# A change to a kernel

A Trainium2 kernel in raw Bass for eight cores. Each change is traced through the code before it is run; then its result is given, and at the end why.

## The inputs

From the reference program:

~~~python
D_MODEL = 1024
BATCH = 1
SEQ = 1024
DEPTH = 1
CHUNK = 64
CONV_DIM = 512
CONV_GROUPS = 8
CONV_WIDTH = 31
N_HEADS = 8
N_KV_HEADS = 2
HEAD_DIM = 64
GQA = N_HEADS // N_KV_HEADS
Q_DIM = N_HEADS * HEAD_DIM
KV_DIM = N_KV_HEADS * HEAD_DIM
MIX_DIM = CONV_DIM + Q_DIM
IN_DIM = 2 * CONV_DIM + Q_DIM + 2 * KV_DIM
WINDOW = 128
WINDOW_CHUNKS = WINDOW // CHUNK
BAND = WINDOW_CHUNKS * CHUNK
D_FF = 2816
N_SUB = 3
RES_WEIGHTS = (0.5, 1.0, 0.5)
EPS = 1e-6
NEG_INF = -1e30
kernel_name = "hymba_conformer_swa_sink_alibi_macaron"
_drawn_inputs = setup_inputs
def setup_inputs(seed: int = 0) -> dict:
    key = jax.random.key(seed)
    ks = jax.random.split(key, 20)
    f32 = jnp.float32
    def nrm(k, shape, fan_in):
        return jax.random.normal(k, shape, f32) * (fan_in ** -0.5)
    return {
        "x": jax.random.normal(ks[0], (BATCH, SEQ, D_MODEL), f32),
        "c": jax.random.normal(ks[1], (BATCH, D_MODEL), f32),
        "ada_w": nrm(ks[2], (DEPTH, D_MODEL, 3 * N_SUB * D_MODEL), D_MODEL),
        "ada_b": 0.01 * jax.random.normal(ks[3], (DEPTH, 3 * N_SUB * D_MODEL), f32),
        "norm_pre": 1.0 + 0.01 * jax.random.normal(ks[4], (DEPTH, N_SUB, D_MODEL), f32),
        "norm_post": 1.0 + 0.01 * jax.random.normal(ks[5], (DEPTH, N_SUB, D_MODEL), f32),
        "ffn1_w_gate": nrm(ks[6], (DEPTH, D_MODEL, D_FF), D_MODEL),
        "ffn1_w_up": nrm(ks[7], (DEPTH, D_MODEL, D_FF), D_MODEL),
        "ffn1_w_down": nrm(ks[8], (DEPTH, D_FF, D_MODEL), D_FF),
        "ffn2_w_gate": nrm(ks[9], (DEPTH, D_MODEL, D_FF), D_MODEL),
        "ffn2_w_up": nrm(ks[10], (DEPTH, D_MODEL, D_FF), D_MODEL),
        "ffn2_w_down": nrm(ks[11], (DEPTH, D_FF, D_MODEL), D_FF),
        "mix_w_in": nrm(ks[12], (DEPTH, D_MODEL, IN_DIM), D_MODEL),
        "conv_w": nrm(ks[13], (DEPTH, CONV_WIDTH, 1, CONV_DIM), CONV_WIDTH),
        "conv_b": 0.01 * jax.random.normal(ks[14], (DEPTH, CONV_DIM), f32),
        "conv_ln_g": 1.0 + 0.01 * jax.random.normal(ks[15], (DEPTH, CONV_DIM), f32),
        "conv_ln_b": 0.01 * jax.random.normal(ks[16], (DEPTH, CONV_DIM), f32),
        "attn_sinks": jax.random.normal(ks[17], (DEPTH, N_HEADS), f32),
        "mix_w_out": nrm(ks[18], (DEPTH, MIX_DIM, D_MODEL), MIX_DIM),
    }
def setup_inputs(seed=0):
    import zlib
    import numpy as np
    out = dict(_drawn_inputs(seed))
    spreads = {}
    factors = {'ada_b': 4.024,
     'norm_pre': 7.872,
     'norm_post': 8.0,
     'conv_b': 64.0,
     'conv_ln_g': 64.0,
     'conv_ln_b': 64.0,
     'attn_sinks': 8.0}
    for name, (base, spread) in spreads.items():
        noise = np.random.default_rng([zlib.crc32(name.encode()), seed]).standard_normal(out[name].shape)
        drawn = base * np.exp(spread * noise) if base else spread * noise
        out[name] = __import__('jax').numpy.asarray(drawn.astype(out[name].dtype))
    for name, factor in factors.items():
        out[name] = (out[name] * factor).astype(out[name].dtype)
    return out
~~~

## The kernel

This version passes the check below. Parts that the changes do not touch are left out, as marked.

~~~python
import numpy as np
import concourse.bass as bass
import concourse.mybir as mybir
from contextlib import ExitStack
from itertools import islice
from concourse.bass_utils import run_bass_kernel_spmd
F32, F32R = mybir.dt.float32, mybir.dt.float32r
ALU, ACT, AX = mybir.AluOpType, mybir.ActivationFunctionType, mybir.AxisListType
N_CORES = 8
P = 128
SEQ, D = 1024, 1024
KT = D // P
OWN = SEQ // N_CORES
CH = 64
HALO = CH
# ... lines 16 to 18 left out
CONV, TAPS = 512, 31
CT = CONV // P
NH, HD = 8, 64
EPS = 1e-6
# ... lines 23 to 28 left out
TOK = (HALO + OWN, HALO + OWN, OWN)
ADAB, NPRE, NPOST = 0, NM * KT, NM * KT + 3 * KT
TAPC = NPOST + 3 * KT
CONVB = TAPC + TAPS * CT
LNG, LNB, SINK = CONVB + CT, CONVB + 2 * CT, CONVB + 3 * CT
# ... lines 34 to 42 stand in the diff
PAIR = 2 * P
def ada_blocks(*mods):
# ... lines 45 to 58 left out
LATE = ADA2[4:6]
# ... lines 60 to 62 left out
CONV_DVE, CONV_PE = (0, 1, 2), (3,)
# ... lines 64 to 66 left out
GROUPS = [GATE1, ADA2[2:4] + ADA2[6:8], GATE_2]
# ... lines 68 to 81 left out
HALVED = (("gu", 0), ("gu", 1))
EARLY = ("g2", 1, 0)
# ... lines 84 to 89 stand in the diff
        if b in IN_PLACE:
            continue
        if b[:2] == ("dn", 0):
# ... lines 93 to 98 stand in the diff
        held[slot].append(b)
        oldest.remove(slot)
        oldest.append(slot)
    return home
HOME = raw_homes()
def build_program():
    nc = bass.Bass("TRN2", target_bir_lowering=False)
    def ext(name, shape, kind="ExternalInput"):
        return nc.dram_tensor(name, shape, F32, kind=kind).ap()
# ... lines 108 to 115 left out
    def sb(name, shape, dt=F32):
        return ctx.enter_context(nc.sbuf_tensor(name, shape, dt))
    def sem(name):
        return ctx.enter_context(nc.semaphore(name))
    with ctx:
        with nc.sbuf_tensor("landed", [P, WS, BLK], F32) as landed_lo:
# ... lines 122 to 125 left out
        h = sb("h", [P, KT * 2 * TOK[0]], F32R)
        act = sb("act", [P, 2 * 4 * P], F32R)
        x_own, x_halo = sb("x_own_sb", [P, D]), sb("x_halo_sb", [P, D])
# ... lines 129 to 135 stand in the diff
        gate_b = sb("gate_b", [P, D])
        pT = xn
        silu_c = sb("silu_c", [P, D])
# ... lines 139 to 149 left out
        xh = x_halo[:, 0:D // 2]
        u_buf = x_halo[:, 0:CT * (HALO + OWN)].rearrange("p (c t) -> p c t", c=CT)
# ... lines 152 to 161 left out
        ident, ones, fold = sb("ident", [P, P]), sb("ones", [P, P]), sb("fold", [P, P])
        cols = sb("cols_sb", [P, NCOLS])
        modacc, modcol = sb("modacc", [P, NM, KT]), sb("modcol", [P, NM, KT])
        r_x, r_y = sb("r_x", [P, 2]), sb("r_y", [P, 2])
# ... lines 166 to 172 stand in the diff
        MX, NEGM, DIFF, SUMS, ES, DEN, RDEN = range(7)
        pgu = ctx.enter_context(nc.psum_tensor("pgu", [P, 4 * 512], F32))
        py = ctx.enter_context(nc.psum_tensor("py", [P, D], F32))
        ph = ctx.enter_context(nc.psum_tensor("ph", [P, D], F32))
        def bank(n):
            return pgu[:, n * 512:(n + 1) * 512]
        def h_view(s):
            return h[:, 0:KT * 2 * TOK[s]].rearrange("p (k c) -> p k c", k=KT)
        T = TOK[0]
# ... lines 182 to 188 left out
        mix_c = ybuf[:, 512:1024].rearrange("p (k c) -> p k c", k=CT)
        mix_a = hf_buf[:, 0:512].rearrange("p (k c) -> p k c", k=CT)
# ... lines 191 to 193 left out
        sink_col, valid = cols[:, SINK:SINK + NH], cols[:, VALID:VALID + 1]
# ... lines 195 to 200 left out
        c_in, cols_in, x_in, xh_in = sem("c_in"), sem("cols_in"), sem("x_in"), sem("xh_in")
        y_out = sem("y_out")
        const_r, dist_r, iota_r, lnh_r = sem("const_r"), sem("dist_r"), sem("iota_r"), sem("lnh_r")
        c_mm, thc_r, silu_r = sem("c_mm"), sem("thc_r"), sem("silu_r")
        thcol_r, silucol_r = sem("thcol_r"), sem("silucol_r")
        row_mm, row_r, col_mm, grp_r = sem("row_mm"), sem("row_r"), sem("col_mm"), sem("grp_r")
        ada_used, mods_r = sem("ada_used"), sem("mods_r")
        hi_r, lo_r = sem("hi_r"), sem("lo_r")
        ssq_r, ssqh_r, xhat_r, xhath_r = sem("ssq_r"), sem("ssqh_r"), sem("xhat_r"), sem("xhath_r")
        t_mm, h_hi_r, h_lo_r = sem("t_mm"), sem("h_hi_r"), sem("h_lo_r")
        to_mm, th_mm, h2a_r, h2v_r = sem("to_mm"), sem("th_mm"), sem("h2a_r"), sem("h2v_r")
        gate_mm, up_mm, g2_mm, down_mm = sem("gate_mm"), sem("up_mm"), sem("g2_mm"), sem("down_mm")
        halo_mm, py_mm = sem("halo_mm"), sem("py_mm")
        act1_hi_r, act1_lo_r = sem("act1_hi_r"), sem("act1_lo_r")
        half_r, mean0_r = sem("half_r"), sem("mean0_r")
# ... lines 216 to 219 left out
        gdiag_r, gb_mm, gb_r = sem("gdiag_r"), sem("gb_mm"), sem("gb_r")
        hsq_r, hs_mm, gh_r, fold_r = sem("hsq_r"), sem("hs_mm"), sem("gh_r"), sem("fold_r")
        x1_r, x1h_r = sem("x1_r"), sem("x1h_r")
        proj_mm, kvq_r = sem("proj_mm"), sem("kvq_r")
        pth_r, u_r = sem("pth_r"), sem("u_r")
        tapd_r, tapp_r, tap_mm = sem("tapd_r"), sem("tapp_r"), sem("tap_mm")
        conv_v, conv_a = sem("conv_v"), sem("conv_a")
# ... lines 227 to 229 left out
        o_hi_r, laf_r = sem("o_hi_r"), sem("laf_r")
        mean_mm, cen_r, sq_r, var_mm = sem("mean_mm"), sem("cen_r"), sem("sq_r"), sem("var_mm")
        lroot_r, yn_r, lth_r, lf_r = sem("lroot_r"), sem("yn_r"), sem("lth_r"), sem("lf_r")
        out_mm = sem("out_mm")
        act_self, dve_self, pool_self = sem("act_self"), sem("dve_self"), sem("pool_self")
# ... lines 235 to 251 left out
        def raw_at(b):
            if b in IN_PLACE:
                return landed_lo[:, WN[b] % WS, :], early_in[WN[b] % WS], 16
            slot, turn, _ = HOME[b]
            return raw[:, slot, :], raw_in[slot], 16 * (turn + 1)
# ... lines 257 to 260 left out
        def own_bank(jj):
            return bank(jj)[:, 0:2 * OWN] if jj < 3 else ph[:, 0:2 * OWN]
# ... lines 263 to 266 left out
        def th_of(j):
            return (th, sg)[j % 2][:, 0:T]
# ... lines 269 to 277 left out
        def used(b):
# ... lines 279 to 289 left out
            return proj_mm, 2 * b[1] + 2
        def split_at(b):
            return WN[b] + 1 + min(WN[b] + 1, len(HALVED))
# ... lines 293 to 299 stand in the diff
        @block.sync
        def _(sp):
            sp.dma_start(c_row[:, :], c_d).then_inc(c_in, 16)
            sp.dma_start(cols[:, :], cols_d).then_inc(cols_in, 16)
            sp.dma_start(x_own[:, :], x_own_d).then_inc(x_in, 16)
            sp.dma_start(xh, x_halo_d).then_inc(xh_in, 16)
            sources = {"ada": lambda b: ada_d[b[1]], "gu": lambda b: gu_d[b[1]], "g2": lambda b: g2_d[b[1], b[2]],
                       "dn": lambda b: dn_d[b[1]][b[2]], "in": lambda b: in_d[b[1]], "out": lambda b: out_d[b[1]]}
            for b in STREAM:
# ... lines 309 to 313 left out
                elif old in PE_ADAS:
                    sp.wait_ge(row_mm, PE_ADAS.index(old) + 1)
                elif old[0] == "ada":
                    sp.wait_ge(ada_used, 2 * (DVE_ADAS.index(old) + 1))
                elif old[:2] == ("dn", 0) or old[0] in ("in", "out"):
                    sp.wait_ge(*used(old))
                else:
                    wait_split(sp, old)
                dst, landed, _ = raw_at(b)
# ... lines 323 to 329 stand in the diff
        def _(pool):
            one = Chain(pool, pool_self)
# ... lines 332 to 337 left out
            pool.affine_select(out=ident[:, :], in_=ident[:, :], compare_op=ALU.not_equal, fill=1.0,
                               base=0, pattern=[[-1, P]], channel_multiplier=1).then_inc(const_r, 1)
# ... lines 340 to 347 left out
            def tap_diags(first, end):
                for n in range(first, end):
                    if not POOL_DIAG[n]:
# ... lines 351 to 357 stand in the diff
            tap_diags(0, PE_TAPS)
        @block.scalar
        def _(a):
            one = Chain(a, act_self)
            act_fn = nc.scalar.activation
            def split_hi(b, first=0, end=BLK):
                src, landed, count = raw_at(b)
                a.wait_ge(landed, count)
# ... lines 366 to 368 left out
            def sum_sq(n):
                one(act_fn(sbuf_s[:, :], x_own[:, :], ACT.Square, accum_out=ssq[:, n, 0:1]))
                act_fn(root[:, n, 0:1], ssq[:, n, 0:1], ACT.Sqrt, bias=eps_col[:, :], scale=1.0 / D).then_inc(ssq_r, 1)
            def halo_sq(n, src):
                act_fn(act[:, 4 * P:8 * P], src, ACT.Square, accum_out=ssq[:, n, 1:2]).then_inc(hsq_r, 1)
            def halo_root(n):
                a.wait_ge(hs_mm, n + 1)
                act_fn(root[:, n, 1:2], halo_sum(n), ACT.Sqrt, bias=eps_col[:, :], scale=1.0 / D).then_inc(ssqh_r, 1)
            loads = iter(range(8))
            def first_copy(n):
# ... lines 379 to 381 left out
                act_fn(first_row[:, n % 2, :], first_at(n)[0], ACT.Copy).then_inc(row_r, 1)
            def first_group(half):
                a.wait_ge(row_mm, PE_ADAS.index(GROUPS[0][2 * half + 1]) + 1)
                act_fn(mod_rows[0][half], (ph[:, 512:1024], bank(3))[half], ACT.Copy).then_inc(grp_r, 1)
            def group_rows(g):
                a.wait_ge(row_mm, PE_ADAS.index(GROUPS[g][-1]) + 1)
                a.wait_ge(col_mm, ADA + g)
                act_fn(x_halo[:, :], (None, pgu, ph)[g][:, 0:PAIR * len(GROUPS[g])], ACT.Copy).then_inc(grp_r, 1)
# ... lines 390 to 409 stand in the diff
                n, T = 2 * s + jj, TOK[s]
                a.wait_ge(t_mm, n + 1)
                a.wait_ge(mods_r, mods_at(3 * s + 1, 2 * jj))
                if n >= 2:
                    a.wait_ge(h_lo_r, n - 1)
                for i in range(2):
                    j = 2 * jj + i
                    last = act_fn(hf[:, n % 2, i * T:(i + 1) * T], t_bank(s, jj)[:, i * T:(i + 1) * T], ACT.Identity,
                                  bias=modcol[:, 3 * s, j:j + 1], scale=amul[:, s, j:j + 1])
                one(last)
                act_fn(h_view(s)[:, 2 * jj:2 * jj + 2, 0:T],
# ... lines 421 to 433 stand in the diff
                last.then_inc(h2a_r, 1)
            def act1_hi(f):
                a.wait_ge(a_r, f + 1)
                act_fn(act1_split(f)[0], act1(f)[:, HALO:T], ACT.Copy).then_inc(act1_hi_r, 1)
# ... lines 438 to 467 left out
            def ffn2():
                for f in range(NU):
# ... lines 470 to 479 left out
                    act_fn(th[:, :], bank(f % 2)[:, 0:2 * P], ACT.Tanh, scale=0.5).then_inc(th2_r, 1)
                    if f == GATE2:
                        gate(2)
                load_table(ACT.Sqrt)
                act2_hi(NU - 1)
# ... lines 485 to 491 stand in the diff
                    for n in range(2):
                        at = slice(n * HALO, (n + 1) * HALO)
# ... lines 494 to 496 left out
                    halo_sq(1, ph[:, 0:512])
# ... lines 498 to 508 stand in the diff
            a.wait_ge(cols_in, 16)
# ... lines 510 to 516 stand in the diff
            h_hi(0, 0)
# ... lines 518 to 523 left out
            for half in range(2):
                split_hi(HALVED[1], half * D, (half + 1) * D)
            ffn1()
# ... lines 527 to 539 stand in the diff
                src = bank(ti % 4)[:, 0:T]
                if kind == "q":
                    last = act_fn(q_buf[:, :, j, :], src[:, HALO:T].rearrange("p (c t) -> p c t", c=2), ACT.Copy,
                                  scale=float(HD) ** -0.5)
                else:
                    last = act_fn((k_buf if kind == "k" else v_buf)[:, :], src, ACT.Copy)
                last.then_inc(kvq_r, 1)
# ... lines 547 to 555 left out
            def mixer_gate_diag():
                a.wait_ge(mods_r, mods_at(5))
# ... lines 558 to 560 left out
            def exps(kv):
                heads = slice(4 * kv, 4 * kv + 4)
                a.wait_ge(mx_r, kv + 1)
                for i in range(4 * kv, 4 * kv + 4):
# ... lines 565 to 572 stand in the diff
            mixer_gate_diag()
            gated(2)
            tap_diags(6, 12)
            gated(3)
# ... lines 577 to 586 stand in the diff
            act_fn(v_tok[:, :, :], bank(2)[:, 0:256].rearrange("p (c d) -> p c d", c=2), ACT.Copy).then_inc(vt_r, 1)
            exps(0)
            a.wait_ge(tap_mm, PE_TAPS)
            for n, ct in enumerate(CONV_PE):
# ... lines 591 to 604 stand in the diff
            a.wait_ge(var_mm, 1)
            act_fn(ln_root[:, :], ph[:, 640:768], ACT.Sqrt, bias=eps_col[:, :], scale=1.0 / CONV).then_inc(lroot_r, 1)
            load_table(ACT.Tanh)
            a.wait_ge(yn_r, 1)
            for ct in range(CT):
                last = act_fn(ybuf[:, 512 + P * ct:512 + P * (ct + 1)], cacc[:, ct, :], ACT.Tanh,
                              bias=lnb_col[:, ct:ct + 1], scale=lng_col[:, ct:ct + 1])
# ... lines 612 to 621 stand in the diff
        def _(dve):
            one = Chain(dve, dve_self)
            TTo, TS, STT = nc.vector.tensor_tensor, nc.vector.tensor_scalar, nc.vector.scalar_tensor_tensor
            def split_lo(b):
                dve.wait_ge(hi_r, split_at(b))
                hi, lo = split_of(b)
                TTo(lo, raw_at(b)[0], hi.bitcast(F32), ALU.subtract).then_inc(lo_r, 1)
# ... lines 629 to 633 left out
            def ada(b, r):
                src, landed, count = raw_at(b)
# ... lines 636 to 676 left out
            class InverseNorm:
# ... lines 678 to 694 left out
                def all(self):
                    self.middle()
                    self.end()
                    self.ready()
            def first_norms():
# ... lines 700 to 708 left out
                own_hat(0)
# ... lines 710 to 716 stand in the diff
            def h_full(s, jj):
                n, T = 2 * s + jj, TOK[s]
                dve.wait_ge(t_mm, n + 1)
                dve.wait_ge(mods_r, mods_at(3 * s + 1, 2 * jj))
                if n >= 2:
                    dve.wait_ge(h_lo_r, n - 1)
                for i in range(2):
                    j = 2 * jj + i
                    last = TS(hf[:, n % 2, i * T:(i + 1) * T], t_bank(s, jj)[:, i * T:(i + 1) * T],
                              amul[:, s, j:j + 1], modcol[:, 3 * s, j:j + 1], ALU.mult, ALU.add)
                one(last)
                input_at[n] = one.mark(nc.vector.tensor_copy(
                    h_view(s)[:, 2 * jj:2 * jj + 2, 0:T], hf[:, n % 2, 0:2 * T].rearrange("p (i t) -> p i t", i=2)))
            def h_lo(s, jj):
                n, T = 2 * s + jj, TOK[s]
                if INPUT_BY[s // 2][jj] == "V":
                    dve.wait_ge(dve_self, input_at[n])
                else:
                    dve.wait_ge(h_hi_r, "".join(INPUT_BY)[:n + 1].count("S"))
                hv = h_view(s)[:, 2 * jj:2 * jj + 2, :]
                TTo(hv[:, :, T:2 * T], hf[:, n % 2, 0:2 * T].rearrange("p (i t) -> p i t", i=2),
                    hv[:, :, 0:T].bitcast(F32), ALU.subtract).then_inc(h_lo_r, 1)
            def h_input(s, first=0):
                for jj in range(first, 4):
                    if jj < 3 and INPUT_BY[s // 2][jj + 1] == "V":
                        h_full(s, jj + 1)
                    h_lo(s, jj)
# ... lines 744 to 777 left out
            def ffn2():
                for f in range(NU):
# ... lines 780 to 790 left out
                    STT(sg[:, :], th[:, :], 1.0, gate_up[:, 0:2 * P], ALU.add, ALU.mult).then_inc(sg2_r, 1)
                    dve.wait_ge(sg2_r, f + 1)
                    if f:
# ... lines 794 to 838 stand in the diff
                last.then_inc(h2v_r, 1)
# ... lines 840 to 887 left out
            adas(ADA1[NF - 1])
# ... lines 889 to 897 stand in the diff
            def conv_tap(ct, tap):
                src = u_buf[:, ct, HALO - TAPS + 1 + tap:HALO - TAPS + 1 + tap + OWN]
                to = (cacc[:, ct, :], codd[:, :])[tap % 2]
                wt = tap_col[:, tap, ct:ct + 1]
                if tap == 0:
                    dve.wait_ge(u_r, ct + 1)
                if tap < 2:
                    if tap == 1 and ct != CONV_DVE[0]:
                        dve.wait_ge(conv_v, CONV_DVE.index(ct))
# ... lines 907 to 910 left out
                chain[tap % 2] = one.mark(ins)
                if tap == TAPS - 1:
# ... lines 913 to 922 stand in the diff
                    conv_tap(ct, tap)
# ... lines 924 to 937 left out
            def weights(kv):
                heads = slice(4 * kv, 4 * kv + 4)
                dve.wait_ge(p_r, kv + 1)
                one(TTo(sm[:, DEN, heads], sm[:, SUMS, heads], sm[:, ES, heads], ALU.add))
                one(nc.vector.reciprocal(sm[:, RDEN, heads], sm[:, DEN, heads]))
                for i in range(4 * kv, 4 * kv + 4):
                    last = TS(s_view[:, i, :], s_view[:, i, :], sm[:, RDEN, i:i + 1], None, ALU.mult)
                last.then_inc(pn_r, 1)
# ... lines 946 to 969 stand in the diff
            one(TTo(ln_var[:, :], ln_var[:, :], ln_r[:, :], ALU.mult))
            one(TTo(ln_var[:, :], ln_var[:, :], ln_r[:, :], ALU.mult))
# ... lines 972 to 981 left out
            dve.wait_ge(lth_r, 1)
# ... lines 983 to 994 stand in the diff
        def _(pe):
            mm = nc.tensor.matmul
            def turn_halo(dst, s, j):
                rows = slice(j // 4 * HALO, (j // 4 + 1) * HALO)
# ... lines 999 to 1006 stand in the diff
                        last.then_inc(t_mm, 1)
                if s == 0:
                    pe.wait_ge(xhath_r, 1)
                    for j in range(KT):
                        last = turn_halo(t_bank(s, j // 2)[:, j % 2 * T:j % 2 * T + HALO], 0, j)
# ... lines 1012 to 1021 stand in the diff
                        last.then_inc(to_mm, 1)
            def halo_transposes():
                pe.wait_ge(xhath_r, 2)
                for j in range(KT):
                    last = turn_halo(halo_bank(j // 4)[:, j % 4 * HALO:(j % 4 + 1) * HALO], 1, j)
                    if j % 4 == 3:
                        last.then_inc(th_mm, 1)
            def keep_busy(dst, count):
                for _ in range(count):
                    mm(dst[:, 0:2 * P], ident[:, :], dist[:, :, :].rearrange("p c k -> p (c k)"), start=True, stop=True)
            def halo_total(n):
                pe.wait_ge(fold_r, 2)
                pe.wait_ge(hsq_r, n + 1)
                mm(halo_sum(n), fold[:, :], ssq[:, n, 1:2], start=True, stop=True).then_inc(hs_mm, 1)
# ... lines 1036 to 1044 left out
            def group_mm(g, blocks):
                for i in blocks:
                    src, landed, count = raw_at(GROUPS[g][i])
                    pe.wait_ge(landed, count)
                    dst = group_dst(g, i)
                    for k in range(KT):
                        q = slice(32 * (k % 4), 32 * (k % 4) + 32)
                        last = mm(dst[q, :], silu_pad[:, k, :], src[:, k * PAIR:(k + 1) * PAIR], start=k < 4, stop=k >= 4)
                    last.then_inc(row_mm, 1)
# ... lines 1054 to 1057 left out
            def group_down(g):
                pe.wait_ge(grp_r, g + 2)
                group_cols(g, range(2 * len(GROUPS[g]))).then_inc(col_mm, 1)
# ... lines 1061 to 1192 left out
            def gate_part(s, parts):
                pe.wait_ge(gdiag_r, s + 1)
                for n in parts:
                    d = slice(n * PAIR, (n + 1) * PAIR)
                    last = mm((pgu, pgu[:, 1024:2048], ph)[s][:, d], ones[:, :], gate_buf[s][:, d], start=True, stop=True)
                return last
# ... lines 1199 to 1219 left out
            def ffn2():
                hv = h_view(2)
                for f in range(NU):
                    if f >= 2:
                        pe.wait_ge(a2_r, f - 1)
                    for half in range(2):
# ... lines 1226 to 1230 left out
                        for jj in range(2 * half, 2 * half + 2):
                            tiles = [(k, k - half * KT // 2) for k in (2 * jj, 2 * jj + 1)]
                            if f == 0:
                                pe.wait_ge(*((h_lo_r, 4 + jj + 1) if jj else (h_hi_r, "".join(INPUT_BY)[:5].count("S"))))
# ... lines 1235 to 1239 left out
                            for k, i in tiles:
                                last = mm(bank(f % 2), hv[:, k, OWN:2 * OWN], hi[:, i, :], start=False, stop=k == KT - 1)
                        last.then_inc(g2_mm, 1)
# ... lines 1243 to 1249 stand in the diff
                        gate(2)
                down2(NU - 1)
            pe.wait_ge(const_r, 1)
# ... lines 1253 to 1261 left out
            group_mm(0, range(1, 4))
            pe.wait_ge(grp_r, 1)
# ... lines 1264 to 1294 stand in the diff
                pe.wait_ge(u_r, ct + 1)
                for tap in range(first, end):
# ... lines 1297 to 1326 stand in the diff
            pe.wait_ge(kvq_r, 6)
            for kv in range(2):
                rows = slice(kv * HD, (kv + 1) * HD)
                for c in range(2):
                    for g in range(2):
                        i = 2 * c + g
                        last = mm(bank(kv)[:, i * P:(i + 1) * P],
                                  q_buf[rows, c, 2 * g:2 * g + 2, :].rearrange("p g t -> p (g t)"),
                                  k_buf[rows, c * CH:c * CH + P], start=True, stop=True)
# ... lines 1336 to 1344 stand in the diff
            def turn_weights(kv):
                pe.wait_ge(pn_r, kv + 1)
                for i in range(4):
# ... lines 1348 to 1359 stand in the diff
                    at = (4 * kv + 2 * c) * P
# ... lines 1361 to 1376 stand in the diff
def kernel(x, c, ada_w, ada_b, norm_pre, norm_post, ffn1_w_gate, ffn1_w_up, ffn1_w_down,
           ffn2_w_gate, ffn2_w_up, ffn2_w_down, mix_w_in, conv_w, conv_b, conv_ln_g, conv_ln_b,
# ... lines 1379 to 1393 left out
        turned = pairs(w.T.reshape(KT, P, D))
# ... lines 1395 to 1397 left out
    both = np.stack([arr(w)[0].reshape(2, KT // 2, P, NU, 2 * P) for w in (ffn2_w_gate, ffn2_w_up)], axis=4)
# ... lines 1399 to 1405 left out
    for kind, j in TILES:
        at = starts[kind](j)
# ... lines 1408 to 1410 left out
    for kt in range(KT):
        at = [kt * P] if kt < CT else [CONV + (kt - 4) * HD, CONV + kt * HD]
# ... lines 1413 to 1431 left out
~~~

## The check

Each version is built for the chip and then run in the instruction-level simulator with its race detector on. The run must end, and the outputs must be finite and agree with the reference within bounds. A version can fail by a data race, a semaphore race, a deadlock, NaN or inf, wrong values, a read of memory that it has not written, or a refusal by the build. The simulator fills memory that was never written with NaN and refuses most reads of bytes that still belong to an earlier tile. The race detector takes semaphore waits and drains, with what follows from them, as order. Queue order serves between TensorE's matmuls and transposes, except in the row-tile case below; on another engine it does not order a compute instruction's write after an earlier compute instruction's read, whatever the distance. It also counts as data races, when nothing orders them, two engines on one PSUM bank and 32-partition quadrant, reads included; two matmuls from different row tiles of one tiling mode into one bank and quadrant; and two Pool instructions in which different Q7 cores both read or both write the same 16 partitions, the cores being counted from each operand's start partition. A wait on an engine's compute instruction covers its earlier compute instructions. Most reads of SBUF or PSUM bytes last written under another tensor's name are refused, padding included.

## Change 1, to the kernel above

~~~diff
--- before.py
+++ after.py
@@ -34,9 +34,11 @@
 VALID = SINK + NH
 CCOL = VALID + 1
 NCOLS = CCOL + KT
-TILES = [(t, j) for j in range(CT) for t in "ba"] + [("k", 0), ("v", 0)] + [("q", g) for g in range(4)]
+TILES = ([("q", 0), ("q", 1)] + [(t, j) for j in range(CT) for t in "ba"] + [("k", 0), ("v", 0)]
+         + [("q", 2), ("q", 3)])
 NT = len(TILES)
-GLU = 2 * CT
+GLU = 2 + 2 * CT
+NEAR = CH // 2
 DIAGS = 19
 ADA = KT // 2
 ROW_MODS = {0: (0, 1, 2, 3), 5: (0, 1, 2, 3), 6: (2, 3), 7: (2, 3), 8: (0, 1, 2, 3)}
@@ -84,6 +86,9 @@
 AHEAD = (EARLY, ("g2", 1, 1), ("dn", 1, 0))
 IN_PLACE = (("g2", 0, 0), ("g2", 0, 1), *AHEAD)
 DN_SLOTS = 2
+FREED = [*[("in", n) for n in range(NT // 2)], GROUPS[1][0], ("out", 2), ("out", 3), LATE[0], ("out", 0), LATE[1], ("out", 1),
+         *GROUPS[1][1:], *GROUPS[2]]
+LATER = [*GROUPS[1][1:], *GROUPS[2], *[("g2", 2, half) for half in range(2)], ("dn", 1, 1)]
 def raw_homes():
     home, held, oldest = {}, [[] for _ in range(RAW)], list(range(RAW))
     for b in STREAM:
@@ -93,6 +98,8 @@
             slot = RAW - DN_SLOTS + b[2] % DN_SLOTS
         elif AT[("gu", 4)] <= AT[b] < AT[("in", 2)]:
             slot = next(n for n in oldest if n < RAW - DN_SLOTS)
+        elif b in LATER:
+            slot = min(oldest, key=lambda n: FREED.index(held[n][-1]) if held[n][-1] in FREED else -1)
         else:
             slot = oldest[0]
         home[b] = slot, len(held[slot]), held[slot][-1] if held[slot] else None
@@ -129,7 +136,7 @@
         work = sb("work", [P, 3 * D])
         xn = work[:, 0:D]
         ybuf, sbuf_s = work[:, D:2 * D], work[:, 2 * D:3 * D]
-        gate_h, yh = ybuf[:, 0:D // 2], ybuf[:, D // 2:D]
+        gate_h, yh = ybuf[:, D // 2:D], ybuf[:, 0:D // 2]
         h2 = work[:, D + D // 2:3 * D].rearrange("p (k t) -> p k t", k=KT)
         hat_own = (ybuf, xn, xn)
         hat_halo = (xn[:, D // 2:D], ybuf[:, 0:D // 2])
@@ -166,7 +173,7 @@
         amul, gcol = sb("amul", [P, 3, KT]), sb("gcol", [P, 3, KT])
         ssq, root = sb("ssq", [P, 6, 2]), sb("root", [P, 6, 2])
         var, newt = sb("var", [P, 6, 2]), sb("newt", [P, 6, 2])
-        half_ssq, mean0 = sb("half_ssq", [P, 3, 2]), sb("mean0", [P, 3])
+        half_ssq, mean0 = sb("half_ssq", [P, 5, 2]), sb("mean0", [P, 5])
         eps_col, loaded = sb("eps_col", [P, 1]), sb("loaded", [P, 8])
         sm = sb("sm", [P, 7, NH])
         maskadd = sb("maskadd", [P, 1])
@@ -293,7 +300,7 @@
         def split_of(b):
             return w_hi[:, WN[b] % WS, :], w_lo[:, WN[b] % WS, :]
         def mods_at(m, j=KT - 1):
-            return {1: 2 * (j // 2) + 2, 2: 9, 3: 10, 4: 11, 5: 13, 6: 15, 7: 16, 8: 17}[m]
+            return {1: 2 * (j // 2) + 2, 2: 9, 3: 10, 4: 12, 5: 13, 6: 15, 7: 14 if j < CT else 16, 8: 17}[m]
         def wait_split(eng, b):
             eng.wait_ge(lo_r, split_at(b))
         block = ctx.enter_context(nc.Block())
@@ -323,7 +330,7 @@
                 sp.dma_start(dst, sources[b[0]](b)).then_inc(landed, 16)
             for n in range(2):
                 d = slice(n * D // 2, (n + 1) * D // 2)
-                sp.wait_ge(x1_r, 3 + n)
+                sp.wait_ge(x1_r, 5 + n)
                 sp.dma_start(y_d[:, d], x_own[:, d]).then_inc(y_out, 16)
             sp.wait_ge(y_out, 32)
         @block.gpsimd
@@ -351,7 +358,7 @@
                         continue
                     if not any(POOL_DIAG[:n]):
                         pool.wait_ge(lnh_r, 1)
-                        pool.wait_ge(proj_mm, 1)
+                        pool.wait_ge(proj_mm, 2)
                     if n >= DIAGS:
                         pool.wait_ge(tap_mm, n - DIAGS + 1)
                     nc.gpsimd.tensor_scalar(tap_home(n), ident[:, :], tap_of(n), None, ALU.mult).then_inc(tapp_r, 1)
@@ -390,20 +397,24 @@
             def load_table(fn):
                 n = next(loads)
                 act_fn(loaded[:, n:n + 1], eps_col[:, :], fn)
+            def half_root(k, n):
+                a.wait_ge(half_r, 2 * k + 2)
+                a.wait_ge(mean0_r, k + 1)
+                act_fn(root[:, n, 0:1], half_ssq[:, k, 1:2], ACT.Sqrt, bias=mean0[:, k:k + 1], scale=1.0 / D).then_inc(ssq_r, 1)
+            def first_norm():
+                a.wait_ge(const_r, 1)
+                a.wait_ge(x_in, 16)
+                sum_sq(0)
+                a.wait_ge(xh_in, 16)
+                halo_sq(0, xh)
+                halo_root(0)
+                load_table(ACT.Tanh)
             def pre_norm(s):
-                if s == 0:
-                    a.wait_ge(const_r, 1)
-                    a.wait_ge(x_in, 16)
-                else:
-                    a.wait_ge(x1_r, s)
-                sum_sq(2 * s)
-                if s < 2:
-                    a.wait_ge(*((x1h_r, 1) if s else (xh_in, 16)))
-                    halo_sq(2 * s, xh)
-                    if s:
-                        first_group(1)
-                    halo_root(2 * s)
-                load_table(ACT.Tanh)
+                for n in range(2):
+                    d = slice(n * 512, (n + 1) * 512)
+                    a.wait_ge(x1_r, 2 * s - 1 + n)
+                    act_fn(sbuf_s[:, d], x_own[:, d], ACT.Square, accum_out=half_ssq[:, 2 * s - 1, n:n + 1]).then_inc(half_r, 1)
+                half_root(2 * s - 1, 2 * s)
             def h_hi(s, jj):
                 if INPUT_BY[s // 2][jj] == "V":
                     return
@@ -421,13 +432,13 @@
                        hf[:, n % 2, 0:2 * T].rearrange("p (i t) -> p i t", i=2), ACT.Copy).then_inc(h_hi_r, 1)
             def h2_part(j, at, src):
                 return act_fn(h2[:, j, at], src, ACT.Identity, bias=modcol[:, 3, j:j + 1], scale=amul[:, 1, j:j + 1])
-            def mixer_input():
+            def mixer_own(jj):
                 a.wait_ge(mods_r, mods_at(4))
-                for jj in (0, 2):
-                    a.wait_ge(to_mm, jj + 1)
-                    for i in range(2):
-                        last = h2_part(2 * jj + i, slice(HALO, T), own_bank(jj)[:, i * OWN:(i + 1) * OWN])
-                    last.then_inc(h2a_r, 1)
+                a.wait_ge(to_mm, jj + 1)
+                for i in range(2):
+                    last = h2_part(2 * jj + i, slice(HALO, T), own_bank(jj)[:, i * OWN:(i + 1) * OWN])
+                last.then_inc(h2a_r, 1)
+            def mixer_halo():
                 a.wait_ge(th_mm, 1)
                 for j in range(4):
                     last = h2_part(j, slice(0, HALO), halo_bank(0)[:, j * HALO:(j + 1) * HALO])
@@ -485,7 +496,7 @@
             def gate(s):
                 a.wait_ge(gb_mm, s + 1)
                 if s:
-                    a.wait_ge(x1_r, s)
+                    a.wait_ge(x1_r, 2 * s)
                 act_fn(gate_b[:, :], (pgu[:, 0:2 * 512], None, ph[:, :])[s], ACT.Copy).then_inc(gb_r, 1)
             def post_norm(s):
                 if s == 0:
@@ -498,11 +509,8 @@
                 for n in range(2):
                     d = slice(n * 512, (n + 1) * 512)
                     a.wait_ge(py_mm, 2 * s + n + 1)
-                    act_fn(sbuf_s[:, d], py[:, d], ACT.Square, accum_out=half_ssq[:, s, n:n + 1]).then_inc(half_r, 1)
-                a.wait_ge(half_r, 2 * s + 2)
-                a.wait_ge(mean0_r, s + 1)
-                act_fn(root[:, 2 * s + 1, 0:1], half_ssq[:, s, 1:2], ACT.Sqrt, bias=mean0[:, s:s + 1],
-                       scale=1.0 / D).then_inc(ssq_r, 1)
+                    act_fn(sbuf_s[:, d], py[:, d], ACT.Square, accum_out=half_ssq[:, 2 * s, n:n + 1]).then_inc(half_r, 1)
+                half_root(2 * s, 2 * s + 1)
                 if s == 0:
                     halo_root(1)
                     first_group(0)
@@ -510,7 +518,7 @@
             act_fn(tanh_col[:, :], cols[:, CCOL:CCOL + KT], ACT.Tanh, scale=0.5).then_inc(thcol_r, 1)
             a.wait_ge(c_mm, 1)
             act_fn(ybuf[:, :], pgu[:, 0:D], ACT.Tanh, scale=0.5).then_inc(thc_r, 1)
-            pre_norm(0)
+            first_norm()
             first_copy(0)
             for half in range(2):
                 split_hi(HALVED[0], half * D, (half + 1) * D)
@@ -527,13 +535,20 @@
             gate(0)
             post_norm(0)
             pre_norm(1)
-            mixer_input()
+            first_group(1)
+            mixer_own(0)
+            a.wait_ge(x1h_r, 1)
+            halo_sq(2, xh)
+            mixer_own(2)
+            halo_root(2)
+            mixer_halo()
+            load_table(ACT.Tanh)
             split_hi(("g2", 0, 0))
             def gated(j):
-                a.wait_ge(proj_mm, 2 * j + 1)
+                a.wait_ge(proj_mm, 2 * j + 3)
                 if j >= 2:
                     a.wait_ge(u_r, j - 1)
-                act_fn(th_of(j), bank(2 * j % 4)[:, 0:T], ACT.Tanh, scale=0.5).then_inc(pth_r, 1)
+                act_fn(th_of(j)[:, NEAR:T], bank((2 * j + 2) % 4)[:, NEAR:T], ACT.Tanh, scale=0.5).then_inc(pth_r, 1)
             def evict(ti):
                 kind, j = TILES[ti]
                 a.wait_ge(proj_mm, ti + 1)
@@ -565,8 +580,10 @@
                     act_fn(s_view[:, i, :], s_view[:, i, :], ACT.Exp, bias=sm[:, NEGM, i:i + 1],
                            accum_out=sm[:, SUMS, i:i + 1])
                 act_fn(sm[:, ES, heads], sm[:, DIFF, heads], ACT.Exp).then_inc(p_r, 1)
+            evict(0)
+            evict(1)
+            gated(0)
             split_hi(("g2", 0, 1))
-            gated(0)
             tap_diags(0, 6)
             split_hi(EARLY)
             gated(1)
@@ -577,10 +594,10 @@
             split_hi(("g2", 1, 1))
             tap_diags(12, DIAGS)
             split_hi(("dn", 1, 0))
-            for ti in range(GLU, GLU + 3):
+            for ti in range(GLU, GLU + 2):
                 evict(ti)
             tap_diags(DIAGS, DIAGS + 6)
-            for ti in range(GLU + 3, NT):
+            for ti in range(GLU + 2, NT):
                 evict(ti)
             tap_diags(DIAGS + 6, PE_TAPS)
             a.wait_ge(vt_mm, 1)
@@ -591,14 +608,14 @@
                 last = act_fn(cacc[:, ct, :], ph[:, P * n:P * (n + 1)], ACT.Identity, bias=convb_col[:, ct:ct + 1])
             last.then_inc(conv_a, 1)
             exps(1)
+            load_table(ACT.Sqrt)
             def turned(kv):
                 a.wait_ge(pT_mm, kv + 1)
                 act_fn(pT[:, kv * 512:(kv + 1) * 512], bank(kv), ACT.Copy).then_inc(pTa_r, 1)
             turned(0)
+            turned(1)
             a.wait_ge(cen_r, 1)
             act_fn(ybuf[:, 0:512], cacc[:, :, :].rearrange("p c t -> p (c t)"), ACT.Square).then_inc(sq_r, 1)
-            turned(1)
-            load_table(ACT.Sqrt)
             a.wait_ge(o_mm, 1)
             act_fn(mix_a[:, :, :].rearrange("p g (c t) -> p c g t", c=2),
                    ph[:, 0:512].rearrange("p (c g t) -> p c g t", c=2, g=4), ACT.Copy).then_inc(o_hi_r, 1)
@@ -612,10 +629,11 @@
             last.then_inc(lth_r, 1)
             load_table(ACT.Sqrt)
             post_norm(1)
+            pre_norm(2)
             group_rows(1)
-            pre_norm(2)
             for jj in range(4):
                 h_hi(2, jj)
+            load_table(ACT.Tanh)
             ffn2()
             post_norm(2)
         @block.vector
@@ -710,7 +728,9 @@
                 halo.ready()
                 halo_hat(0)
             def own_hat(s):
-                TS(hat_own[s][:, :], x_own[:, :], r_x[:, 0:1], None, ALU.mult).then_inc(xhat_r, 1)
+                for n in range(2 if s else 1):
+                    d = slice(n * 512, (n + 1) * 512) if s else slice(0, D)
+                    TS(hat_own[s][:, d], x_own[:, d], r_x[:, 0:1], None, ALU.mult).then_inc(xhat_r, 1)
             def halo_hat(s):
                 TS(hat_halo[s][:, :], xh, r_x[:, 1:2], None, ALU.mult).then_inc(xhath_r, 1)
             input_at = [0] * 8
@@ -794,45 +814,52 @@
                         dve.wait_ge(a2_mm, f)
                     STT(a_f[:, :], sg[:, :], 0.5, gate_up[:, 2 * P:4 * P], ALU.mult, ALU.mult).then_inc(a2_r, 1)
                 act2_lo(NU - 1)
+            def first_half(k):
+                dve.wait_ge(half_r, 2 * k + 1)
+                TS(mean0[:, k:k + 1], half_ssq[:, k, 0:1], 1.0 / D, EPS, ALU.mult, ALU.add).then_inc(mean0_r, 1)
             def residual(s):
                 dve.wait_ge(gb_r, s + 1)
+                first_half(2 * s)
                 for n in range(2):
                     d = slice(n * 512, (n + 1) * 512)
-                    dve.wait_ge(half_r, 2 * s + n + 1)
-                    if n == 0:
-                        TS(mean0[:, s:s + 1], half_ssq[:, s, 0:1], 1.0 / D, EPS, ALU.mult, ALU.add).then_inc(mean0_r, 1)
+                    dve.wait_ge(py_mm, 2 * s + n + 1)
                     at = one.mark(TTo(xn[:, d], py[:, d], gate_b[:, d], ALU.mult))
-                dve.wait_ge(mean0_r, s + 1)
+                dve.wait_ge(mean0_r, 2 * s + 1)
                 dve.wait_ge(ssq_r, 2 * s + 2)
-                InverseNorm(r_y, 2 * s + 1, 0, halves=s).all()
+                InverseNorm(r_y, 2 * s + 1, 0, halves=2 * s).all()
                 dve.wait_ge(dve_self, at)
-                parts = 2 if s == 2 else 1
-                for n in range(parts):
-                    d = slice(n * D // parts, (n + 1) * D // parts)
+                for n in range(2):
+                    d = slice(n * 512, (n + 1) * 512)
                     STT(x_own[:, d], xn[:, d], r_y[:, 0:1], x_own[:, d], ALU.mult, ALU.add).then_inc(x1_r, 1)
             def second_input():
+                first_half(1)
                 dve.wait_ge(ssqh_r, 2)
                 InverseNorm(r_y, 1, 1).all()
+                dve.wait_ge(mean0_r, 2)
+                dve.wait_ge(ssq_r, 3)
+                InverseNorm(r_x, 2, 0, halves=1).all()
+                own_hat(1)
                 STT(xh, yh, r_y[:, 1:2], xh, ALU.mult, ALU.add).then_inc(x1h_r, 1)
-                dve.wait_ge(ssq_r, 3)
-                InverseNorm(r_x, 2, 0).all()
-                own_hat(1)
+            def halo_input():
                 dve.wait_ge(ssqh_r, 3)
                 InverseNorm(r_x, 2, 1).all()
                 halo_hat(1)
             def third_input():
+                first_half(3)
+                dve.wait_ge(mean0_r, 4)
                 dve.wait_ge(ssq_r, 5)
-                InverseNorm(r_x, 4, 0).all()
+                InverseNorm(r_x, 4, 0, halves=3).all()
                 own_hat(2)
             def h2_part(j, at, src):
                 return TS(h2[:, j, at], src, amul[:, 1, j:j + 1], modcol[:, 3, j:j + 1], ALU.mult, ALU.add)
-            def mixer_input():
+            def mixer_own():
                 dve.wait_ge(mods_r, mods_at(4))
                 for jj in (1, 3):
                     dve.wait_ge(to_mm, jj + 1)
                     for i in range(2):
                         last = h2_part(2 * jj + i, slice(HALO, T), own_bank(jj)[:, i * OWN:(i + 1) * OWN])
                     last.then_inc(h2v_r, 1)
+            def mixer_halo():
                 dve.wait_ge(th_mm, 2)
                 for j in range(4, KT):
                     last = h2_part(j, slice(0, HALO), halo_bank(1)[:, (j - 4) * HALO:(j - 3) * HALO])
@@ -889,9 +916,10 @@
             halo_gate()
             residual(0)
             second_input()
-            mixer_input()
+            mixer_own()
+            halo_input()
+            mixer_halo()
             split_lo(("g2", 0, 0))
-            split_lo(("g2", 0, 1))
             dve.wait_ge(lnh_r, 1)
             dve.wait_ge(dist_r, 1)
             chain = [0, 0]
@@ -913,10 +941,10 @@
                     dve.wait_ge(dve_self, one.n)
                     TTo(cacc[:, ct, :], cacc[:, ct, :], codd[:, :], ALU.add).then_inc(conv_v, 1)
             def glu(j):
-                dve.wait_ge(proj_mm, 2 * j + 2)
+                dve.wait_ge(proj_mm, 2 * j + 4)
                 dve.wait_ge(pth_r, j + 1)
-                one(STT(u_buf[:, j, :], th_of(j), 1.0, bank(2 * j % 4 + 1)[:, 0:T], ALU.add, ALU.mult))
-                TS(u_buf[:, j, 0:HALO], u_buf[:, j, 0:HALO], valid, None, ALU.mult).then_inc(u_r, 1)
+                one(STT(u_buf[:, j, NEAR:T], th_of(j)[:, NEAR:T], 1.0, bank((2 * j + 3) % 4)[:, NEAR:T], ALU.add, ALU.mult))
+                TS(u_buf[:, j, NEAR:HALO], u_buf[:, j, NEAR:HALO], valid, None, ALU.mult).then_inc(u_r, 1)
             taps = iter([(ct, tap) for ct in CONV_DVE for tap in range(TAPS)])
             def conv_taps(count):
                 for ct, tap in islice(taps, count):
@@ -946,24 +974,24 @@
             glu(0)
             modulation(5, 0, KT, 0)
             conv_taps(6)
+            split_lo(("g2", 0, 1))
+            glu(1)
+            conv_taps(10)
             split_lo(EARLY)
-            glu(1)
-            conv_taps(15)
             glu(2)
-            conv_taps(16)
+            conv_taps(10)
             glu(3)
-            conv_taps(12)
-            split_lo(("g2", 1, 1))
-            conv_taps(TAPS * CT)
+            conv_taps(50)
             alibi(0)
             alibi(1)
+            conv_taps(TAPS * CT)
             weights(0)
+            weights(1)
             dve.wait_ge(mean_mm, 1)
             for ct in range(CT):
                 last = STT(cacc[:, ct, :], ph[:, 512:640], -1.0 / CONV, cacc[:, ct, :], ALU.mult, ALU.add)
             last.then_inc(cen_r, 1)
-            weights(1)
-            split_lo(("dn", 1, 0))
+            split_lo(("g2", 1, 1))
             dve.wait_ge(lroot_r, 1)
             TS(ln_var[:, :], ph[:, 640:768], 1.0 / CONV, EPS, ALU.mult, ALU.add)
             one(nc.vector.reciprocal(ln_r[:, :], ln_root[:, :]))
@@ -983,12 +1011,17 @@
             STT(ybuf[:, 512:1024], ybuf[:, 512:1024], 1.0, ybuf[:, 0:512], ALU.add, ALU.mult).then_inc(lf_r, 1)
             dve.wait_ge(gb_mm, 2)
             nc.vector.tensor_copy(gate_b[:, :], pgu[:, 1024:2048]).then_inc(gb_r, 1)
+            split_lo(("dn", 1, 0))
             adas(LATE)
             residual(1)
             third_input()
+            h_full(2, 1)
+            h_lo(2, 0)
+            h_lo(2, 1)
             modulation(6, KT // 2, KT, 1)
             modulation(7, KT // 2, KT, 1)
-            h_input(2)
+            h_lo(2, 2)
+            h_lo(2, 3)
             ffn2()
             residual(2)
         @block.tensor
@@ -999,8 +1032,9 @@
                 return nc.tensor.transpose(dst, hat_halo[s][rows, j % 4 * P:(j % 4 + 1) * P], ident[rows, rows])
             def transposes(s):
                 T = TOK[s]
-                pe.wait_ge(xhat_r, s + 1)
                 for j in range(KT):
+                    if j % CT == 0:
+                        pe.wait_ge(xhat_r, 4 + j // CT if s else 1)
                     at = (j % 2 + 1) * T
                     last = nc.tensor.transpose(t_bank(s, j // 2)[:, at - OWN:at], hat_own[s][:, j * P:(j + 1) * P], ident[:, :])
                     if s == 2 and j % 2:
@@ -1012,10 +1046,11 @@
                         if j % 2:
                             last.then_inc(t_mm, 1)
             def own_transposes():
-                pe.wait_ge(xhat_r, 2)
                 pe.wait_ge(gb_r, 1)
                 pe.wait_ge(gh_r, 1)
                 for j in range(KT):
+                    if j % CT == 0:
+                        pe.wait_ge(xhat_r, 2 + j // CT)
                     last = nc.tensor.transpose(own_bank(j // 2)[:, j % 2 * OWN:(j % 2 + 1) * OWN],
                                                hat_own[1][:, j * P:(j + 1) * P], ident[:, :])
                     if j % 2:
@@ -1243,7 +1278,8 @@
                     if f:
                         down2(f - 1)
                     else:
-                        group_mm(2, range(3, 4))
+                        pe.wait_ge(mods_r, mods_at(7))
+                        group_mm(2, range(2, 4))
                     if f == 1:
                         group_down(2)
                     if f == GATE2:
@@ -1264,31 +1300,30 @@
             group_cols(0, range(0, 4))
             pe.wait_ge(gb_r, 1)
             pe.wait_ge(gh_r, 1)
-            keep_busy(bank(0), 3)
-            halo_total(2)
             keep_busy(bank(0), 1)
-            own_transposes()
             pe.wait_ge(grp_r, 2)
             group_cols(0, range(4, 8)).then_inc(col_mm, 1)
-            halo_transposes()
-            keep_busy(bank(3), 4)
+            own_transposes()
+            halo_total(2)
             def part(ti, tiles):
                 b = ("in", ti // 2)
                 src, landed, count = raw_at(b)
                 pe.wait_ge(landed, count)
                 w = src[:, (ti % 2) * D:(ti % 2 + 1) * D]
-                at = slice(HALO if TILES[ti][0] == "q" else 0, T)
+                at = slice({"q": HALO, "a": NEAR, "b": NEAR}.get(TILES[ti][0], 0), T)
                 for k in tiles:
                     last = mm(bank(ti % 4)[:, at], w[:, k * P:(k + 1) * P], h2[:, k, at], start=k == 0, stop=k == KT - 1)
                 if k == KT - 1:
                     last.then_inc(proj_mm, 1)
             def tile(ti):
-                if ti >= 12:
-                    pe.wait_ge(kvq_r, ti - 11)
-                elif ti >= 4 and ti % 2:
-                    pe.wait_ge(u_r, ti // 2 - 1)
-                elif ti >= 4:
-                    pe.wait_ge(pth_r, ti // 2 - 1)
+                if ti >= 4:
+                    kind, j = TILES[ti - 4]
+                    if kind == "b":
+                        pe.wait_ge(pth_r, j + 1)
+                    elif kind == "a":
+                        pe.wait_ge(u_r, j + 1)
+                    else:
+                        pe.wait_ge(kvq_r, j + 1 if kind == "q" else 3)
                 part(ti, range(KT))
             def conv(first, end):
                 ct = CONV_PE[0]
@@ -1297,30 +1332,33 @@
                     pe.wait_ge(*diag_by(tap))
                     mm(ph[:, 0:P], tap_home(tap), u_buf[:, ct, HALO - TAPS + 1 + tap:HALO - TAPS + 1 + tap + OWN],
                        start=tap == 0, stop=tap == TAPS - 1).then_inc(tap_mm, 1)
-            def out_rows(kt):
-                src, landed, count = raw_at(("out", kt // 2))
+            def out_rows(*kts):
+                src, landed, count = raw_at(("out", kts[0] // 2))
                 pe.wait_ge(landed, count)
-                w = src[:, (kt % 2) * D:(kt % 2 + 1) * D]
-                if kt % CT == 0:
-                    pe.wait_ge(o_hi_r if kt else lf_r, 1)
+                if kts[0] % CT == 0:
+                    pe.wait_ge(o_hi_r if kts[0] else lf_r, 1)
                 for n in range(2):
                     d = slice(n * 512, (n + 1) * 512)
-                    last = mm(py[:, d], (mix_a if kt >= CT else mix_c)[:, kt % CT, :], w[:, d], start=kt == CT, stop=kt == CT - 1)
+                    for kt in kts:
+                        w = src[:, (kt % 2) * D:(kt % 2 + 1) * D]
+                        last = mm(py[:, d], (mix_a if kt >= CT else mix_c)[:, kt % CT, :], w[:, d], start=kt == CT, stop=kt == CT - 1)
                     if kt == CT - 1:
                         last.then_inc(py_mm, 1)
                 if kt != CT - 1:
-                    last.then_inc(out_mm, 1)
+                    last.then_inc(out_mm, 2)
+            for jj in range(KT // 2):
+                pe.wait_ge((h2a_r, h2v_r)[jj % 2], jj // 2 + 1)
+                part(0, range(2 * jj, 2 * jj + 2))
+            halo_transposes()
+            tile(1)
             pe.wait_ge(h2a_r, 3)
-            pe.wait_ge(h2v_r, 1)
-            part(0, range(0, 4))
             pe.wait_ge(h2v_r, 3)
-            part(0, range(4, KT))
-            for ti in range(1, GLU + 2):
+            for ti in range(2, GLU + 2):
                 tile(ti)
             conv(0, 12)
             for ti in range(GLU + 2, NT):
                 tile(ti)
-            pe.wait_ge(kvq_r, 3)
+            pe.wait_ge(kvq_r, 4)
             for c in range(2):
                 last = nc.tensor.transpose(bank(2)[:, c * P:(c + 1) * P], v_buf[:, c * CH:c * CH + P], ident[:, :])
             last.then_inc(vt_mm, 1)
@@ -1336,9 +1374,9 @@
                 last.then_inc(s_mm, 1)
             conv(12, TAPS)
             pe.wait_ge(vt_r, 1)
-            gate_part(1, range(0, 2))
+            gate_part(1, range(0, 4)).then_inc(gb_mm, 1)
+            pe.wait_ge(conv_a, 1)
             pe.wait_ge(conv_v, len(CONV_DVE))
-            pe.wait_ge(conv_a, 1)
             for ct in range(CT):
                 last = mm(ph[:, 512:640], ones[:, :], cacc[:, ct, :], start=ct == 0, stop=ct == CT - 1)
             last.then_inc(mean_mm, 1)
@@ -1348,12 +1386,7 @@
                     last = nc.tensor.transpose(bank(kv)[:, i * P:(i + 1) * P], s_view[:, 4 * kv + i, :], ident[:, :])
                 last.then_inc(pT_mm, 1)
             turn_weights(0)
-            gate_part(1, range(2, 4)).then_inc(gb_mm, 1)
             turn_weights(1)
-            pe.wait_ge(sq_r, 1)
-            for ct in range(CT):
-                last = mm(ph[:, 640:768], ones[:, :], ybuf[:, P * ct:P * (ct + 1)], start=ct == 0, stop=ct == CT - 1)
-            last.then_inc(var_mm, 1)
             for kv in range(2):
                 pe.wait_ge(pTa_r, kv + 1)
                 for c in range(2):
@@ -1361,16 +1394,19 @@
                     last = mm(ph[kv * HD:(kv + 1) * HD, 256 * c:256 * (c + 1)],
                               v_tok[:, c, kv * HD:(kv + 1) * HD], pT[:, at:at + 2 * P], start=True, stop=True)
             last.then_inc(o_mm, 1)
+            pe.wait_ge(sq_r, 1)
+            for ct in range(CT):
+                last = mm(ph[:, 640:768], ones[:, :], ybuf[:, P * ct:P * (ct + 1)], start=ct == 0, stop=ct == CT - 1)
+            last.then_inc(var_mm, 1)
             group_mm(1, range(0, 1))
-            for kt in (*range(CT, KT), *range(CT)):
-                out_rows(kt)
+            for kt in (*range(CT, KT, 2), *range(0, CT, 2)):
+                out_rows(kt, kt + 1)
             group_mm(1, range(1, 4))
-            group_down(1)
             group_mm(2, range(0, 2))
             pe.wait_ge(gb_r, 2)
+            pe.wait_ge(grp_r, 3)
             transposes(2)
-            pe.wait_ge(mods_r, mods_at(7))
-            group_mm(2, range(2, 3))
+            group_down(1)
             ffn2()
     return nc
 _PROGRAM = {}
~~~

### Trace

1. Hunks in order.
 - TILES puts q0 and q1 first; NT = 14, GLU = 10, NEAR = 32.
 - FREED and LATER: `raw` slot choice for late blocks.
 - `gate_h`/`yh` swap halves of `ybuf`.
 - `half_ssq` and `mean0` grow to 5 rows.
 - `mods_at`: 4→12, 7→14 for j<4.
 - SP: `x1_r` 5+n. Pool: `proj_mm` 2.
 - ACT: `half_root`, `first_norm`, `pre_norm` in halves on `x1_r`; `mixer_own`/`mixer_halo`; `gate` waits `x1_r` 2s; evict order; both `turned` before the Square; `pre_norm(2)` before `group_rows(1)`.
 - DVE: `own_hat` in halves, `first_half`, `residual` waiting on `py_mm`, `halo_input`, conv/alibi order, explicit third h input.
 - PE: transposes by half, halo work later, `part(0)` in pairs, `gate_part(1)` whole, `out_rows` in pairs, `out_mm` += 2, group 2 split 2+2.

2. Tile banks. ti%4 gives q0→0, q1→1, b0→2, a0→3, b1→0, …, k→2, v→3, q2→0, q3→1. `tile(4)` waits `kvq_r` 1, `tile(6)` waits `pth_r` 1, `tile(9)` waits `u_r` 2, `tile(13)` waits `u_r` 4. ACT evicts 0, 1, 10, 11, 12, 13, so `kvq_r` 1..6 match. `pe.wait_ge(kvq_r, 4)` covers k and v before bank 2 is rewritten. `gated(j)` uses bank (2j+2)%4 after `proj_mm` 2j+3, and `glu(j)` bank (2j+3)%4 after 2j+4. These agree.

3. NEAR = 32: does conv read unwritten columns? The first tap reads from HALO−TAPS+1 = 34, and `u_buf` is written from 32. K and V tiles still run from 0, after `h2a_r` 3 and `h2v_r` 3.

4. Early `part(0)`. Trips jj = 0..3 wait `h2a_r` 1, `h2v_r` 1, `h2a_r` 2, `h2v_r` 2. Each increment follows the corresponding own pair. It streams columns 64..191 of `h2`, which are the own columns. Bank 0 is written after ACT's `own_bank(0)` read; `tile(1)` writes bank 1 after DVE's read. Positions of `halo_bank` and `halo_sum` are left out and are not guessed at.

5. `yh` is now `ybuf[:, 0:512]`, where `halo_hat(1)` also writes. Is DVE's write ordered after its own earlier read in `STT(xh, yh, ...)`? That STT gives `x1h_r`; ACT waits for it before `halo_sq(2, xh)`, then `hsq_r` 3, `hs_mm` 3, `ssqh_r` 3, on which `halo_input` waits. The chain orders it. `h2` overlaps `gate_h`, but its writers wait `to_mm`, which follows `own_hat(1)`, and that follows the halo gating on DVE.

6. Counts. `x1_r` is now two per residual: 2, 4, 6. `pre_norm(1)` waits 1, 2; `pre_norm(2)` waits 3, 4; `gate(2)` waits 4; SP waits 5, 6. `half_r`: k = 0..4 give 2k+1 and 2k+2 in ACT order post0, pre1, post1, pre2, post2. `mean0_r` follows the same k on DVE. `ssq_r` runs 1..6 and is waited at 1, 2, 3, 4, 5, 6. All agree.

7. `residual(s)` and the `py` banks. `py` is [P, 1024] fp32, so `py[:, 0:512]` and `py[:, 512:1024]` are each one 2 KiB bank's worth. ACT in `post_norm` for each n: `a.wait_ge(py_mm, 2 * s + n + 1)`, then a Square reading `py[:, d]` with `.then_inc(half_r, 1)`. DVE formerly waited `half_r` 2s+n+1 before reading half n, so it read each half after ACT had finished it. Now it has `dve.wait_ge(py_mm, 2 * s + n + 1)` and `TTo(xn[:, d], py[:, d], gate_b[:, d], ALU.mult)`.
 Does another wait stand in for it? With s = 0:
 - `gb_r` 1 comes from ACT's `gate(0)`, before `post_norm(0)`.
 - `first_half(0)` waits `half_r` 1, which covers ACT's Square of half 0. Trip n = 0 is therefore ordered.
 - Trip n = 1 adds only `py_mm` 2, a PE increment. ACT's Square of `py[:, 512:1024]` gives `half_r` 2, which DVE has not waited for.

8. Can the reverse order hold, with ACT's second Square after DVE's product? ACT before that Square waits only `py_mm` 2; the `mean0_r` wait stands later, in `half_root`. DVE's `mean0_r` and `ssq_r` waits come after both TTo instructions. So ACT and DVE are both released by the same `py_mm` 2 and read the same bank over all 128 partitions. The Trainium skill's PSUM page says that two engines on one bank and quadrant collide, ScalarE reads against VectorE reads included. The same gap recurs at s = 1 (`half_r` 5 waited, 6 needed) and s = 2 (9 waited, 10 needed).

9. Attention tail, for deadlock. DVE: 76 taps, alibi 0 and 1, 17 taps, weights 0 and 1, mean. ACT: exps(0), `conv_a`, exps(1), turned 0 and 1, Square. PE: `conv_a`, `conv_v`, mean, turn 0, turn 1, output product, `sq_r`, var. Each wait names something already reachable. `gate_part(1)` fills banks 2 and 3 after `vt_r` and the v evict. Var's bank is written after `cen_r` through `sq_r`.

10. `out_rows` pairs run (4,5), (6,7), (0,1), (2,3); start falls at kt 4 and stop at kt 3 for each n; `out_mm` reaches 2, 4, 6. `transposes(2)` waits `gb_r` 2 and `grp_r` 3, covering both halves of `pgu`. INPUT_BY, STREAM and the column destination of `group_cols` are left out, so the third input's split and the slot table stay unsettled.

11. Forecast. The fault met first is the second `py` half in `residual(0)`: ScalarE's Square and VectorE's product read one PSUM bank with no wait between them in either direction. Being unordered on the waits themselves, it does not depend on a chance schedule. No build refusal or earlier deadlock follows from the printed lines. A data race is expected.

Verdict before the run: it fails with a data race (chance of passing: 4 in 100).

### Result

The version failed with a data race.

~~~text
PsumBankConflict: PSUM bank conflict (core 0): DVE READ(py) and the earlier Activation READ(py) both use PSUM bank 5, partitions 0-31, and nothing orders them: the earlier instruction is Activation instruction #150 and engine DVE is only synchronized with Activation instructions through #149.
Prior Instruction I-714 : ACT Activation out=[dt.float32@work_set+2560:[[3072, 128], [1, 512]], dt.float32@half_ssq_set+1:[[10, 128], [1, 1]]] in=[dt.float32@py_set+512:[[1024, 128], [1, 512]], 0, 1, 0] func=ActivationFunctionType.Square  update:S[half_r]++1
Current Instruction I-1552 : DVE TensorTensor out=[dt.float32@work_set+512:[[3072, 128], [1, 512]]] in=[dt.float32@py_set+512:[[1024, 128], [1, 512]], dt.float32@gate_b_set+512:[[1024, 128], [1, 512]]] op=AluOpType.mult  update:S[dve_self]++1
~~~

## Trying a fix

Steps 7 and 8 of the trace found this fault. The TensorTensor on DVE reads `py` from column 512, bank 5. DVE is ordered through Activation #149, while the Square is #150. A repair must make DVE wait for `half_r` 4s+n+1, counted over five norms, at every s.

~~~diff
--- before.py
+++ after.py
@@ -823,5 +823,5 @@
                 for n in range(2):
                     d = slice(n * 512, (n + 1) * 512)
-                    dve.wait_ge(py_mm, 2 * s + n + 1)
+                    dve.wait_ge(half_r, 4 * s + n + 1)
                     at = one.mark(TTo(xn[:, d], py[:, d], gate_b[:, d], ALU.mult))
                 dve.wait_ge(mean0_r, 2 * s + 1)
~~~

Before each product DVE now waits for the Square of the same half, at counts 1 and 2, 5 and 6, 9 and 10. Each Square follows its `py_mm` wait, so PE's writes stay covered. ACT needs `mean0_r` only after both Squares, and `first_half` gives it before the loop, so no cycle arises. The remaining risk is a later fault in the slot table, the split modulation or left-out bank positions. Chance of passing: 66 in 100.

The patched version passed the check.

The run confirms that the version ends, finds no race and gives values within bounds; it was not run on a chip. The patch cures the fault: each product now follows the Square of its own half. It gives up only the overlap over the second half, which is the collision itself; over the first half `first_half(2 * s)` already made DVE wait for the Square. The try's "must" is too strong: ACT's Square of the second half could instead wait for DVE's product of that half, which already raises `dve_self`, as the message shows. For the first half that order would deadlock, since DVE waits for that Square in `first_half` before its product.

## Why change 1 failed

The rule that decides the case stands in the check and in the Trainium skill's PSUM page: two engines on one bank and 32-partition quadrant must be ordered, reads included. Before the change, `dve.wait_ge(half_r, 2 * s + n + 1)` kept each product behind ACT's Square of the same half. A chip would be exposed too: that page measures ScalarE and VectorE reads colliding, with wrong data and status 1004. Whether these two overlap in time on a chip is not run.

The trace in hindsight. The forecast was right, and by the real cause. Step 7 decided it, by noting that trip n = 1 "adds only `py_mm` 2"; step 8 closed the reverse order, and both hold. The message confirms them at s = 0.

Recounted: `half_r` needs 2, 6 and 10 for the second halves, against 1, 5 and 9 awaited. The taps before the alibi calls are 6 + 10 + 10 + 50 = 76, leaving 17 of 93.

The failing run did not reach the gaps at s = 1 and s = 2; the patched version has neither. Step 5's order for `gate_h` leans on `halo_gate`, which is not printed, and step 9 on the unprinted `alibi`. The doubts over `INPUT_BY`, `STREAM` and `group_cols` in step 10 are settled for the check by the patched version passing.

To carry over. When a change swaps a wait on another reader's signal for a wait on the producer's, check whether that old wait also kept two engines' reads of one PSUM bank apart, and test each loop trip separately, since a nearby wait may cover only the first.
